# A change to a kernel

A Trainium2 kernel in raw Bass. Each change is traced through the code before it is run; then its result is given, and at the end why.

## The inputs

From the reference program:

~~~python
D_MODEL = 1024
BATCH = 1
SEQ = 256
DEPTH = 1
D_MIX = D_MODEL
HEAD_DIM = 64
SB_HEADS = 8
SB_WIDTH = SB_HEADS * HEAD_DIM
SG_HEADS = 8
SG_WIDTH = SG_HEADS * HEAD_DIM
D_IN = 3 * SB_WIDTH + 2 * SG_WIDTH
CHUNK = 128
Q_BLOCK = 128
N_GROUPS = 4
EXPERTS_PER_GROUP = 8
TOP_K = 2
D_EXPERT = 512
EPS = 1e-6
DA_HEADS = 4
DA_DIM = 64
NSA_HEADS = 8
NSA_GROUPS = 2
NSA_DIM = 64
NSA_CMP_BLOCK = 32
NSA_SEL_BLOCK = 64
NSA_TOPN = 16
NSA_WINDOW = 512
NSA_CMP_HIDDEN = 256
MEM_LEN = 256
CA_HEADS = 4
CA_DIM = 128
PEER_HEADS = 8
PEER_NKEYS = 128
PEER_EXPERTS = PEER_NKEYS * PEER_NKEYS
PEER_DKEY = 256
PEER_TOPK = 16
PEER_CHUNK = 128
DA_QK = DA_HEADS * 2 * DA_DIM
DA_V = DA_HEADS * 2 * DA_DIM
NSA_Q = NSA_HEADS * NSA_DIM
NSA_KV = 6 * NSA_GROUPS * NSA_DIM
NSA_G = NSA_HEADS * 3
IN_SIZES = (DA_QK, DA_QK, DA_V, NSA_Q, NSA_KV, NSA_G, D_MODEL, D_MODEL)
IN_TOTAL = DA_QK * 2 + DA_V + NSA_Q + NSA_KV + NSA_G + 2 * D_MODEL
_drawn_inputs = setup_inputs
def setup_inputs(seed=0):
    out = dict(first_inputs(seed))
    for name, value in second_inputs(seed + 1).items():
        if name != "x":
            out[name + "_2"] = value
    return out
def setup_inputs(seed=0):
    import zlib
    import numpy as np
    out = dict(_drawn_inputs(seed))
    spreads = {}
    factors = {'sg_norm_g': 4.612,
     'b_spatial': 3.265,
     'sb_out_norm_g': 3.105,
     'sg_out_norm_g': 3.976,
     'ffn_norm_g': 2.678,
     'b_router_group': 4.22,
     'b_router_expert': 4.327,
     'norm_mix_2': 4.17,
     'diff_subln_2': 5.756,
     'nsa_cmp_pos_2': 3.514,
     'nsa_ck_w1_2': 2.689,
     'nsa_ck_w2_2': 2.679,
     'norm_cross_2': 8.0,
     'norm_mem_2': 8.0,
     'norm_ffn_2': 45.961,
     'norm_final_2': 8.027}
    for name, (base, spread) in spreads.items():
        noise = np.random.default_rng([zlib.crc32(name.encode()), seed]).standard_normal(out[name].shape)
        drawn = base * np.exp(spread * noise) if base else spread * noise
        out[name] = __import__('jax').numpy.asarray(drawn.astype(out[name].dtype))
    for name, factor in factors.items():
        out[name] = (out[name] * factor).astype(out[name].dtype)
    return out
~~~

## The kernel

This version passes the check below. Parts that the changes do not touch are left out, as marked.

~~~python
from contextlib import ExitStack
import concourse.bass as bass
from concourse import mybir
F32 = mybir.dt.float32
U32 = mybir.dt.uint32
ALU = mybir.AluOpType
ACT = mybir.ActivationFunctionType
AX = mybir.AxisListType.X
EPS = 1e-6
SLOTS = 64
D = 1024
NC_CONST = dict(ident=128, tri=128, neg=128, m01=128, negu=128, neg1=128, one=128, dist=384, cmpb=128, cmpv=16,
                bd=512, esel=64, iota=128)
NC_SMALL = dict(g_attn=8, g_mix=8, g_ffn=8, g_nmix=8, g_sub=1, g_cross=8, g_mem=8, g_peer=8, bsp=8, pos=32,
                lam=256, rb=36)
NC_ROWS = dict(sg=512, fin1=1024)
class Queue:
    def __init__(self, sem):
        self.sem, self.n, self.items, self.seen = sem, 0, [], {}
    def wait(self, *tokens):
        for t in tokens:
            if t is None:
                continue
            sem, v = t
            if self.seen.get(id(sem), 0) < v:
                self.seen[id(sem)] = v
                self.items.append(lambda e, sem=sem, v=v: e.wait_ge(sem, v))
    def raw(self, f, *tokens):
        self.wait(*tokens)
        self.items.append(f)
    def do(self, f, *tokens):
        self.wait(*tokens)
        self.n += 1
        self.items.append(lambda e: f(e).then_inc(self.sem, 1))
        return (self.sem, self.n)
    def last(self):
        return (self.sem, self.n) if self.n else None
    def branch(self, sem, flag):
        q = Queue(sem)
        q.seen = dict(self.seen)
        self.items.append((flag, q.items))
        return q
def replay(e, items):
    for f in items:
        if isinstance(f, tuple):
            v = e.value_load(f[0], min_val=0, max_val=1)
            with e.If(v > 0):
                replay(e, f[1])
        else:
            f(e)
def program(nc, stage, x, const, small, rows, w_in, w_sp, w_out, w_r, w_gate, w_up, w_down, mem, w_in2, ck1, ck2,
            w_a, w_b, w_out2, w_cq, w_ckv, w_co, w_pq, subk, peer_u, peer_v, fin2, out):
    ctx = ExitStack()
    with ctx:
        def sb(name, shape, dt=F32):
            return ctx.enter_context(nc.sbuf_tensor(name, shape, dt))
        def sem(name):
            return ctx.enter_context(nc.semaphore(name))
        NR = 6
        AR = sb("AR", [128, 8 * 4096])
        Wk = sb("Wk", [128, 9200])
        Hs = sb("Hs", [128, 2 * D])
        XSs = sb("XSs", [128, 2 * D])
        NTs = sb("NTs", [128, 8 * 256])
        CO = sb("CO", [128, sum(NC_CONST.values())])
        SM = sb("SM", [128, sum(NC_SMALL.values())])
        RW = sb("RW", [128, sum(NC_ROWS.values())])
        ST = sb("ST", [128, 64])
        PSt = ctx.enter_context(nc.psum_tensor("PS", [128, 8 * 512], F32))
        def parts(t, widths):
            at, d = 0, {}
            for k, n in widths.items():
                d[k] = t[:, at:at + n]
                at += n
            return d
        co, sm, rw = parts(CO, NC_CONST), parts(SM, NC_SMALL), parts(RW, NC_ROWS)
        ident = co["ident"]
        H = Hs[:, :].rearrange("p (t d) -> p t d", t=2)
        XS = XSs[:, :].rearrange("p (t d) -> p t d", t=2)
        NT = NTs[:, :].rearrange("p (c t) -> p c t", c=8)
        def P(b, n=1):
            return PSt[:, b * 512:(b + n) * 512]
        pe, act, dve, pool = (Queue(sem(f"s_{n}")) for n in ("pe", "act", "dve", "pool"))
        sp = Queue(sem("s_sp"))
        qs = (pe, act, dve, pool)
        def bar():
            for a in qs:
                for b in qs:
                    a.wait(b.last())
        nload = [0]
        def load(q, dst, src, *tokens):
            nload[0] += 1
            s = sem(f"ld{nload[0]}")
            q.raw(lambda e: e.dma_start(dst, src).then_inc(s, 16), *tokens)
            return (s, 16)
        ring_sem = [sem(f"ring{i}") for i in range(NR)]
        ring_n, ring_free = [0], [[] for _ in range(NR)]
        def unit(src, shape_str, **kw):
            n = ring_n[0]
            ring_n[0] += 1
            s = n % NR
            npart = src.shape[0]
            cols = 1
            for z in src.shape[1:]:
                cols *= z
            dst = AR[0:npart, s * 4096:s * 4096 + cols]
            to = dst.rearrange("p (a n) -> p a n", a=src.shape[1]) if len(src.shape) == 3 else dst
            sp.raw(lambda e: e.dma_start(to, src).then_inc(ring_sem[s], 16), *ring_free[s])
            return dst.rearrange(shape_str, **kw), (ring_sem[s], 16 * (n // NR + 1)), s
        def done(slot, *tokens):
            ring_free[slot] = list(tokens)
        class Bump:
            def __init__(self, t, lo, hi):
                self.t, self.lo, self.at, self.hi = t, lo, lo, hi
            def __call__(self, n, s=None, p=128, **kw):
                a = self.t[0:p, self.at:self.at + n]
                self.at += n
                assert self.at <= self.hi, (self.at, self.hi)
                return a.rearrange(s, **kw) if s else a
            def reset(self):
                self.at = self.lo
        wk = Bump(Wk, 0, 9200)
        w2 = Bump(AR, NR * 4096, 8 * 4096)
        def mm(o, l, r, start, stop):
            return lambda e: e.matmul(o, l, r, start=start, stop=stop, skip_group_check=True)
        def tr(o, i, n=128):
            return lambda e: e.transpose(o, i, ident[0:n, 0:n])
        def bc(ap, shape):
            return ap.broadcast_to(shape)
        t_x = load(act, H, x.rearrange("(t p) d -> p t d", p=128))
# ... lines 131 to 133 left out
        for q in (pe, act, dve, pool):
            q.wait(t_x, t_co, t_sm, t_rw)
        def rstd(ss, n, width, *tokens):
            a = dve.do(lambda e: e.tensor_scalar(ss, ss, 1.0 / width, EPS, ALU.mult, ALU.add), *tokens)
            b = act.do(lambda e: e.activation(ss, ss, ACT.Sqrt), a)
            return dve.do(lambda e: e.reciprocal(ss, ss), b)
        def square_sum(src, junk, ss, *tokens):
            return act.do(lambda e: e.activation(junk, src, ACT.Square, accum_out=ss), *tokens)
# ... lines 142 to 162 left out
        def norm_turn(src, dst, gain):
            ts = [square_sum(src[:, tt, :], XS[:, tt, :], ST[:, tt:tt + 1]) for tt in range(2)]
            r = rstd(ST[:, 0:2], 2, D, *ts)
            for tt in range(2):
                t = dve.do(lambda e, tt=tt: e.tensor_scalar(XS[:, tt, :], src[:, tt, :], ST[:, tt:tt + 1], None, ALU.mult), r)
            turn_all(XS, dst, 8, lambda c: gain[:, c:c + 1], 0, True, t)
            bar()
        def proj(o, lhs, rhs, n, *tokens, q=pe):
            q.wait(*tokens)
            for c in range(n):
                f = mm(o, lhs(c), rhs(c), c == 0, c == n - 1)
                if c < n - 1:
                    q.raw(f)
                else:
                    return q.do(f)
        bank_free = [[] for _ in range(8)]
        def proj_turned(u, src, dst, banks, scale=None):
# ... lines 180 to 193 left out
        def proj_tokens(u, src, banks, evac, ncol=512, nchunk=8):
            w, tw, slot = u
            toks = []
            for tt in range(2):
                b = banks[tt]
                o = P(b)[:, 0:ncol]
                t = proj(o, lambda c: src[:, c, tt * 128:(tt + 1) * 128], lambda c: w[:, c, 0:ncol], nchunk, tw, *bank_free[b])
                k = evac(tt, o, t)
                bank_free[b] = [k]
                toks.append(k)
            done(slot, t)
            return toks
        def add_residual(srcs, units, nchunk):
            for j, u in enumerate(units):
                def evac(tt, o, t, j=j):
                    h = H[:, tt, j * 512:(j + 1) * 512]
                    return dve.do(lambda e: e.tensor_tensor(h, o, h, ALU.add), t)
                proj_tokens(u, srcs, [2 * j, 2 * j + 1], evac, nchunk=nchunk)
        def copy_out(dst):
            return lambda tt, o, t: act.do(lambda e: e.activation(dst[:, tt, :], o, ACT.Copy), t)
        def finish(src):
            bar()
            t = dve.do(lambda e: e.tensor_copy(XS, src)) if src is not None else dve.last()
            s = sem("s_out")
            sp.raw(lambda e: e.dma_start(out.rearrange("(t p) d -> p t d", p=128), XS).then_inc(s, 16), t)
            sp.raw(lambda e: e.wait_ge(s, 16))
        def emit():
            with nc.Block() as block:
                for q, reg in ((sp, block.sync), (pe, block.tensor), (act, block.scalar), (dve, block.vector),
                               (pool, block.gpsimd)):
                    @reg
                    def _(e, q=q):
                        replay(e, q.items)
        def w8(src, i):
            return unit(src[i], "p (c n) -> p c n", c=8)
        def mixers():
# ... lines 230 to 233 left out
            WS = wk(1024, "p (h t) -> p h t", h=8)
            MX = wk(2048, "p (t n) -> p t n", t=2)
            U1 = wk(1024, "p (t n) -> p t n", t=2)
            SP = w2(3072)
            T1 = w2(3072)
            VG = w2(1024, "p (t n) -> p t n", t=2)
# ... lines 240 to 243 left out
            def gelu_out(dst):
                return lambda tt, o, t: act.do(lambda e: e.activation(dst[:, tt, :], o, ACT.Gelu_apprx_tanh), t)
# ... lines 246 to 287 left out
            A = T1.rearrange("p (b h t) -> p b h t", b=3, h=8)
# ... lines 289 to 322 left out
        def experts():
# ... lines 324 to 326 left out
            WR = wk(288, "p (c n) -> p c n", c=8)
            LG = wk(72, "p (t n) -> p t n", t=2)
# ... lines 329 to 331 left out
            X8 = ctx.enter_context(nc.sbuf_tensor("X8", [128, 2, 2, 8], U32))
            XF = wk(32, "p (a t n) -> p a t n", a=2, t=2)
            OG = wk(8, "p (t n) -> p t n", t=2)
            OE = wk(32, "p (a t n) -> p a t n", a=2, t=2)
            EX = wk(64, "p (t n) -> p t n", t=2)
            CB = wk(64, "p (t n) -> p t n", t=2)
            SL = wk(64, "p (t n) -> p t n", t=2)
            FL = ctx.enter_context(nc.sbuf_tensor("FL", [128, 1], mybir.dt.int32))
# ... lines 340 to 345 left out
                def chain(f, q=dve):
                    nonlocal t
                    t = q.do(f, t)
# ... lines 349 to 391 left out
            RK = wk(64, "p (t n) -> p t n", t=2)
            CR = wk(64, "p (t n) -> p t n", t=2)
# ... lines 394 to 412 left out
            moe_rest(CR, FL[0:1, 0:1], t_flag)
            last_norm(rw["fin1"], H)
            bar()
            dve.wait(load(act, rw["fin1"], fin2))
        def moe_slots(CB, RK, t_rk):
            XG = w2(4096, "p (b c n) -> p b c n", b=2, c=8)
            PG = wk(1024, "p (b t n) -> p b t n", b=2, t=2)
            PC = wk(1024, "p (b t n) -> p b t n", b=2, t=2)
            HP = wk(1024, "p (b n) -> p b n", b=2)
            SG = w2(512, "p (b n) -> p b n", b=2)
            HM = w2(512, "p (b n) -> p b n", b=2)
            YS = w2(1024, "p (b n) -> p b n", b=2)
# ... lines 425 to 428 left out
            def prep(g):
                b = g % 2
                for tt in range(2):
                    pg = PG[:, b, tt, :].rearrange("p (e s) -> p e s", e=4)
                    pc = PC[:, b, tt, :].rearrange("p (e s) -> p e s", e=4)
                    rk = bc(RK[:, tt, 4 * g:4 * g + 4].unsqueeze(2), [128, 4, 64])
                    cb = bc(CB[:, tt, 4 * g:4 * g + 4].unsqueeze(2), [128, 4, 64])
                    t = dve.do(lambda e, pg=pg, rk=rk: e.tensor_tensor(pg, slot, rk, ALU.is_equal), t_rk, pg_free[b])
                    t2 = dve.do(lambda e, pg=pg, pc=pc, cb=cb: e.tensor_tensor(pc, pg, cb, ALU.mult), t, pc_free[b])
                pg_tok[g], pc_tok[g] = t, t2
                xg_tok[g] = []
# ... lines 440 to 455 left out
            def scatter(ex):
                b = ex % 2
                for tt in range(2):
                    for j in range(2):
                        r = slice(64 * j, 64 * j + 64)
                        t = pe.do(mm(P(2 * tt + j), HP[r, b, 256 + tt * 128:384 + tt * 128], YS[r, b, :], ex == 0, ex == 31),
                                  ys_tok[ex])
                ys_free[b] = hp_free[b] = t
# ... lines 464 to 467 left out
            for ex in range(32):
# ... lines 469 to 474 left out
                G = P(4 + b)
# ... lines 476 to 508 left out
        def moe_rest(CR, flag, t_flag):
            for q in (pe, act, dve, sp):
                q.wait(t_flag)
            fp, fa, fd, fs = (q.branch(sem(f"f_{n}"), flag) for n, q in (("pe", pe), ("act", act), ("dve", dve), ("sp", sp)))
            fs.wait(*(q.last() for q in qs), *(t for f in ring_free for t in f))
            SG = w2(1024, "p (t n) -> p t n", t=2)
            HM = w2(1024, "p (t n) -> p t n", t=2)
            HT = w2(1024, "p (t c n) -> p t c n", t=2, c=4)
            sems = [sem(f"f_ld{i}") for i in range(NR)]
            slot_free = [None] * NR
            free = {b: None for b in range(4, 8)}
            def weights(n, src, c):
                s = n % NR
                dst = AR[:, s * 4096:(s + 1) * 4096]
                fs.raw(lambda e: e.dma_start(dst, src.rearrange("(p c) n -> p (c n)", c=c)).then_inc(sems[s], 16), slot_free[s])
                return dst.rearrange("p (c n) -> p c n", c=c), (sems[s], 16 * (n // NR + 1)), s
            for ex in range(32):
                g, tg, sg_ = weights(3 * ex, w_gate[ex], 8)
                u, tu, su_ = weights(3 * ex + 1, w_up[ex], 8)
                d, td, sd_ = weights(3 * ex + 2, w_down[ex], 4)
                hm = []
                for tt in range(2):
                    x8 = lambda c: NT[:, c, tt * 128:tt * 128 + 128]
                    a = proj(P(4 + 2 * tt), x8, lambda c: g[:, c, :], 8, tg, free[4 + 2 * tt], q=fp)
                    b = proj(P(5 + 2 * tt), x8, lambda c: u[:, c, :], 8, tu, free[5 + 2 * tt], q=fp)
                    s = fa.do(lambda e, tt=tt: e.activation(SG[:, tt, :], P(4 + 2 * tt), ACT.Silu), a)
                    h = fd.do(lambda e, tt=tt, ex=ex: e.scalar_tensor_tensor(
                        HM[:, tt, :], SG[:, tt, :], CR[:, tt, ex:ex + 1], P(5 + 2 * tt), ALU.mult, ALU.mult), s, b)
                    hm.append(h)
                    free[5 + 2 * tt] = h
                slot_free[sg_], slot_free[su_] = a, b
                for tt in range(2):
                    for c in range(4):
                        t = fp.do(tr(P(4 + 2 * tt)[:, c * 128:(c + 1) * 128], HM[:, tt, c::4]), hm[tt])
                    k = fa.do(lambda e, tt=tt: e.activation(HT[:, tt, :, :], P(4 + 2 * tt).rearrange("p (c n) -> p c n", c=4),
                                                            ACT.Copy), t)
                    free[4 + 2 * tt] = k
                    for j in range(2):
                        for c in range(4):
                            t = fp.do(mm(P(2 * tt + j), HT[:, tt, c, :], d[:, c, j * 512:(j + 1) * 512],
                                         ex == 0 and c == 0, ex == 31 and c == 3), k, td)
                slot_free[sd_] = t
            for tt in range(2):
                for j in range(2):
                    h = H[:, tt, j * 512:(j + 1) * 512]
                    fd.do(lambda e, h=h, b=2 * tt + j: e.tensor_tensor(h, P(b), h, ALU.add), t)
            for q in (fp, fa, fd, fs):
                q.wait(fp.last(), fa.last(), fd.last())
        def last_norm(gain, dst):
            ts = [square_sum(H[:, tt, :], XS[:, tt, :], ST[:, tt:tt + 1]) for tt in range(2)]
            r = rstd(ST[:, 0:2], 2, D, *ts)
            for tt in range(2):
                dve.do(lambda e, tt=tt: e.scalar_tensor_tensor(dst[:, tt, :], H[:, tt, :], ST[:, tt:tt + 1], gain,
                                                               ALU.mult, ALU.mult), r)
        def mixers2():
# ... lines 564 to 568 left out
            VA = wk(1024, "p (t n) -> p t n", t=2)
            OAT = wk(1024, "p (m t) -> p m t", m=4)
            OBT = wk(1024, "p (m t) -> p m t", m=4)
            S = wk(4 * 384, "p (i n) -> p i n", i=4)
            PT = wk(4 * 384, "p (i n) -> p i n", i=4)
            VB = wk(560, "p (t n) -> p t n", t=2)
# ... lines 575 to 608 left out
            def turn_map(i, *tokens):
                b = 2 + turn_bank[0] % 2
                turn_bank[0] += 1
                for j in range(3):
                    t = pe.do(tr(P(b)[:, j * 128:(j + 1) * 128], S[:, i % 4, j * 128:(j + 1) * 128]), *tokens, *bank_free[b])
                s_free[i % 4] = [t]
                k = act.do(lambda e: e.activation(PT[:, i % 4, :], P(b)[:, 0:384], ACT.Copy), t, *pt_free[i % 4])
                bank_free[b] = [k]
                return k
# ... lines 618 to 660 left out
            GT = w2(48, "p (t n) -> p t n", t=2)
            act.do(lambda e: e.activation(GT, VB[:, :, 256:280], ACT.Sigmoid))
            KP = w2(512, "p (g c l) -> p g c l", g=2, c=8)
            HID = w2(64, "p (b h n) -> p b h n", b=2, h=2)
            CK2 = w2(256, "p (b h n) -> p b h n", b=2, h=2)
            KCT = w2(8)
            VC = w2(128, p=8)
            BDV = w2(512, p=64)
            SC = w2(128, "p (t h c) -> p t h c", t=2, h=8)
            CS = w2(64, "p (k t h) -> p k t h", k=4, t=2)
            PCT = w2(256, p=64)
# ... lines 672 to 705 left out
            def chain(f, q=dve):
                nonlocal t
                t = q.do(f, t)
# ... lines 709 to 752 left out
            SGA = w2(2048, "p (t n) -> p t n", t=2)
            SGB = w2(2048, "p (t n) -> p t n", t=2)
            for j in range(4):
                dst = (SGA, SGB)[j // 2]
                def evac(tt, o, t, dst=dst, j=j):
                    return act.do(lambda e: e.activation(dst[:, tt, (j % 2) * 512:(j % 2) * 512 + 512], o, ACT.Sigmoid), t)
# ... lines 759 to 779 left out
        def cross():
            wk.reset()
            w2.reset()
            MT = w2(2048, "p (c t) -> p c t", c=8)
            MM = w2(2048, "p (t d) -> p t d", t=2)
            t = load(act, MM, mem.rearrange("(t p) d -> p t d", p=128), dve.last(), pe.last(), pool.last())
            act.wait(t)
            dve.wait(t)
            norm_turn(MM, MT, sm["g_mem"])
            norm_turn(H, NT, sm["g_cross"])
            qT = wk(1024, "p (m t) -> p m t", m=4)
            kT = wk(1024, "p (m t) -> p m t", m=4)
            V = wk(1024, "p (t n) -> p t n", t=2)
            OT = wk(1024, "p (m t) -> p m t", m=4)
# ... lines 794 to 799 left out
            S = w2(2048, "p (t h n) -> p t h n", t=2, h=4)
            PT = w2(2048, "p (m h n) -> p m h n", m=2, h=4)
# ... lines 802 to 838 left out
        def peer():
            wk.reset()
            w2.reset()
            norm_turn(H, NT, sm["g_peer"])
            RG = wk(8192)
            b1 = Bump(Wk, 0, 8192)
            I1T, I2T, GTT = wk(256), wk(256), wk(256)
            SK = b1(2048, "p (a n) -> p a n", a=16)
            QP = b1(1024, "p (a t) -> p a t", a=4)
            TS = b1(512, "p (a k) -> p a k", a=32)
            TF = b1(512, "p (a k) -> p a k", a=32)
            TIi = b1(512, "p (a k) -> p a k", a=32).bitcast(U32)
            BS = b1(256, "p (a k) -> p a k", a=16)
            BJ = b1(256, "p (a k) -> p a k", a=16).bitcast(U32)
            BA = b1(256, "p (a k) -> p a k", a=16).bitcast(U32)
            BF = b1(512, "p (c a k) -> p c a k", c=2, a=16)
            BG = b1(256, "p (a k) -> p a k", a=16)
            II = b1(512, "p (c t n) -> p c t n", c=2, t=2)
            gs = b1(32, "p (k a) -> p k a", k=2)
            S = w2(4096, "p (a n) -> p a n", a=32)
            CA = w2(4096, "p (a n) -> p a n", a=16)
            t_sk = load(act, SK, subk.rearrange("p (a n) -> p a n", a=16), dve.last(), pe.last(), pool.last())
            qp_free = [[] for _ in range(4)]
            for ui in range(4):
                w, tw, slot = w8(w_pq, ui)
                for m in range(4):
                    hc = ui * 4 + m
                    b = hc % 4
                    o = P(b)[:, 0:256]
                    t = proj(o, lambda c: w[:, c, m * 128:(m + 1) * 128], lambda c: NT[:, c, :], 8, tw, *bank_free[b])
                    k = act.do(lambda e, m=m, o=o: e.activation(QP[:, m, :], o, ACT.Copy), t, *qp_free[m])
                    bank_free[b] = [k]
                    b = 4 + hc % 4
# ... lines 872 to 878 left out
                done(slot, t)
            bar()
            def top16(src, vals, idx, n):
                for a in range(n):
                    t = dve.do(lambda e, a=a: e.max(vals[:, a, 0:8], src[:, a, :]))
                dve.wait(t)
                for a in range(n):
                    t = dve.do(lambda e, a=a: e.max_index(idx[:, a, 0:8], vals[:, a, 0:8], src[:, a, :]))
                dve.wait(t)
                for a in range(n):
                    t = dve.do(lambda e, a=a: e.match_replace(src[:, a, :], vals[:, a, 0:8], src[:, a, :], -3e38))
                dve.wait(t)
                for a in range(n):
                    t = dve.do(lambda e, a=a: e.max(vals[:, a, 8:16], src[:, a, :]))
                dve.wait(t)
                for a in range(n):
                    t = dve.do(lambda e, a=a: e.max_index(idx[:, a, 8:16], vals[:, a, 8:16], src[:, a, :]))
                dve.wait(t)
            top16(S, TS, TIi, 32)
            t = dve.do(lambda e: e.tensor_copy(TF, TIi))
            ts5 = TS.rearrange("p (t h c) k -> p t h c k", t=2, c=2)
            for tt in range(2):
                v = CA.rearrange("p (t h) (a b) -> p t h a b", t=2, a=16)[:, tt]
                t = dve.do(lambda e, v=v, tt=tt: e.tensor_tensor(v, bc(ts5[:, tt, :, 0, :].unsqueeze(3), [128, 8, 16, 16]),
                                                                 bc(ts5[:, tt, :, 1, :].unsqueeze(2), [128, 8, 16, 16]), ALU.add), t)
            dve.wait(t)
            top16(CA, BS, BJ, 16)
            def chain(f, q=dve):
                nonlocal t
                t = q.do(f, t)
            chain(lambda e: e.tensor_tensor(BG, BS, bc(BS[:, :, 0:1], [128, 16, 16]), ALU.subtract))
            chain(lambda e: e.activation(BG, BG, ACT.Exp), act)
            chain(lambda e: e.tensor_reduce(gs[:, 0, :], BG, AX, ALU.add))
            chain(lambda e: e.reciprocal(gs[:, 1, :], gs[:, 0, :]))
            chain(lambda e: e.tensor_tensor(BG, BG, bc(gs[:, 1, :].unsqueeze(2), [128, 16, 16]), ALU.mult))
            chain(lambda e: e.tensor_scalar(BA, BJ, 4, None, ALU.logical_shift_right))
            chain(lambda e: e.tensor_copy(BF[:, 0], BA))
            chain(lambda e: e.tensor_scalar(BA, BJ, 15, None, ALU.bitwise_and))
            chain(lambda e: e.tensor_copy(BF[:, 1], BA))
            tf5 = TF.rearrange("p (t h c) k -> p t h c k", t=2, c=2)
            EQ = S.rearrange("p (z a) n -> p z (a n)", z=2)
            for c in range(2):
                for tt in range(2):
                    q = EQ[:, tt, :].rearrange("p (h k a) -> p h k a", h=8, k=16)
                    bf = BF[:, c].rearrange("p (t h) k -> p t h k", t=2)[:, tt]
                    chain(lambda e, q=q, bf=bf: e.tensor_tensor(q, bc(bf.unsqueeze(3), [128, 8, 16, 16]),
                                                                bc(co["iota"][:, 0:16].unsqueeze(1).unsqueeze(1), [128, 8, 16, 16]),
                                                                ALU.is_equal))
                    chain(lambda e, q=q, tt=tt, c=c: e.tensor_tensor(q, q, bc(tf5[:, tt, :, c, :].unsqueeze(2), [128, 8, 16, 16]),
                                                                     ALU.mult))
                    chain(lambda e, q=q, tt=tt, c=c: e.tensor_reduce(II[:, c, tt, :].rearrange("p (h k) -> p h k", h=8), q, AX,
                                                                     ALU.add))
            bg = BG.rearrange("p (t h) k -> p t (h k)", t=2)
            for n, (src, dst) in enumerate(((II[:, 0], I1T), (II[:, 1], I2T), (bg, GTT))):
                for tt in range(2):
                    t1 = pe.do(tr(P(n)[:, tt * 128:tt * 128 + 128], src[:, tt, :]), t)
                act.do(lambda e, n=n, dst=dst: e.activation(dst, P(n)[:, 0:256], ACT.Copy), t1)
            bar()
            C = AR[:, :].rearrange("p (t n) -> p t n", t=256)
            OA = XSs[:, 0:1024].rearrange("p (b k n) -> p b k n", b=2, k=4)
            OB = XSs[:, 1024:2048].rearrange("p (b k n) -> p b k n", b=2, k=4)
            io = co["iota"]
            oh_free, pf = [None, None], [None] * 4
            for g in range(64):
                b = g % 2
                for k in range(4):
                    tok = g * 4 + k
                    ta = dve.do(lambda e, b=b, k=k, tok=tok: e.tensor_scalar(OA[:, b, k, :], io, I1T[:, tok:tok + 1],
                                                                            GTT[:, tok:tok + 1], ALU.is_equal, ALU.mult), oh_free[b])
                    tb = pool.do(lambda e, b=b, k=k, tok=tok: e.tensor_scalar(OB[:, b, k, :], io, I2T[:, tok:tok + 1], None,
                                                                             ALU.is_equal), oh_free[b])
                pb = 4 + g % 4
                for k in range(4):
                    t = pe.do(mm(P(pb)[:, k * 128:k * 128 + 128], OA[:, b, k, :], OB[:, b, k, :], True, True), ta, tb, pf[g % 4])
                oh_free[b] = t
                pf[g % 4] = act.do(lambda e, g=g, pb=pb: e.activation(C[:, 4 * g:4 * g + 4, :],
                                                                     P(pb).rearrange("p (k n) -> p k n", k=4), ACT.Copy), t)
            t_c = act.last()
            first = [dve.last(), pe.last(), act.last()]
            UR = RG[:, 0:4096].rearrange("p (b c n) -> p b c n", b=4, c=8)
            VR = RG[:, 4096:8192].rearrange("p (b n) -> p b n", b=4)
            us, vs = [sem(f"us{i}") for i in range(4)], [sem(f"vs{i}") for i in range(4)]
            GE = XSs[:, 0:512].rearrange("p (b n) -> p b n", b=2)
            WT = XSs[:, 512:1024].rearrange("p (b n) -> p b n", b=2)
            u_free = [first] * 4
            v_free = [first] * 4
            s_tok, w_tok = {}, {}
            ge_free, wt_free, sf = [None] * 2, [None] * 2, [pf[i] for i in range(4)]
            dve.wait(t_c)
            def stage1(i):
                s = i % 4
                sp.raw(lambda e: e.dma_start(UR[:, s], peer_u[i].rearrange("p (c n) -> p c n", c=8)).then_inc(us[s], 16), *u_free[s])
                sp.raw(lambda e: e.dma_start(VR[:, s], peer_v[:, i, :]).then_inc(vs[s], 16), *v_free[s])
                o = P(4 + s)[:, 0:256]
                t = proj(o, lambda c: UR[:, s, c, :], lambda c: NT[:, c, :], 8, (us[s], 16 * (i // 4 + 1)), sf[s])
                u_free[s] = [t]
                b = i % 2
                a = act.do(lambda e: e.activation(GE[:, b, :], o, ACT.Gelu), t, ge_free[b], oh_free[0], oh_free[1])
                sf[s] = a
                w = dve.do(lambda e: e.tensor_tensor(WT[:, b, :], GE[:, b, :], C[:, :, i], ALU.mult), a, wt_free[b])
                ge_free[b] = w
                w_tok[i] = w
            def stage2(i):
                s, b = i % 4, i % 2
                for tt in range(2):
                    for j in range(2):
                        t = pe.do(mm(P(2 * tt + j), WT[:, b, tt * 128:tt * 128 + 128], VR[:, s, j * 512:j * 512 + 512],
                                     i == 0, i == 127), w_tok[i], (vs[s], 16 * (i // 4 + 1)))
                v_free[s] = [t]
                wt_free[b] = t
            for i in range(128):
                stage1(i)
# ... lines 991 to 993 left out
            bar()
            for tt in range(2):
                for j in range(2):
                    h = H[:, tt, j * 512:(j + 1) * 512]
                    dve.do(lambda e, h=h, b=2 * tt + j: e.tensor_tensor(h, P(b), h, ALU.add))
            bar()
            last_norm(rw["fin1"], XS)
        for n, f in enumerate((mixers, experts, mixers2, cross, peer)):
            f()
            if stage == n + 1 and stage < 5:
# ... lines 1004 to 1041 left out
    def pc(v):
        return v.reshape(128, -1)
    def tile(v):
        return np.broadcast_to(v.reshape(1, -1), (128, v.size))
# ... lines 1046 to 1052 left out
    rows = dict(sg=tile(f["sg_norm_g"][0]), fin1=tile(f["final_norm_g"]))
    def units(w):
        return np.ascontiguousarray(w.reshape(128, 8, -1, 512).transpose(2, 0, 1, 3)).reshape(-1, 128, 4096)
# ... lines 1056 to 1069 left out
        rows=np.concatenate([rows[k] for k in NC_ROWS], 1),
# ... lines 1071 to 1077 left out
        peer_u=f["peer_u_2"][0].reshape(128, 128, 128, 8).transpose(1, 2, 3, 0).reshape(128, 128, 1024),
        peer_v=f["peer_v_2"][0].reshape(128, 128, 1024),
    )
    return {k: np.ascontiguousarray(v) for k, v in a.items()}
STAGE = 5
def kernel(**inputs):
# ... lines 1084 to 1088 left out
    for name, a in layout(inputs).items():
        arrays[f"in_{name}"] = a
        args[name] = nc.dram_tensor(f"in_{name}", a.shape, mybir.dt.from_np(a.dtype), kind="ExternalInput").ap()
    args["out"] = nc.dram_tensor("out_0", (256, D), F32, kind="ExternalOutput").ap()
# ... lines 1093 to 1096 left out
~~~

## The check

Each version is built for the chip and then run in the instruction-level simulator with its race detector on. The run must end, and the outputs must be finite and agree with the reference within bounds. A version can fail by a data race, a semaphore race, a deadlock, NaN or inf, wrong values, a read of memory that it has not written, or a refusal by the build. The simulator fills memory that was never written with NaN and refuses most reads of bytes that still belong to an earlier tile.

## Change 1, to the kernel above

~~~diff
--- before.py
+++ after.py
@@ -2,6 +2,7 @@
 import concourse.bass as bass
 from concourse import mybir
 F32 = mybir.dt.float32
+F32R = mybir.dt.float32r
 U32 = mybir.dt.uint32
 ALU = mybir.AluOpType
 ACT = mybir.ActivationFunctionType
@@ -52,8 +53,13 @@
             w_a, w_b, w_out2, w_cq, w_ckv, w_co, w_pq, subk, peer_u, peer_v, fin2, out):
     ctx = ExitStack()
     with ctx:
+        place = {}
         def sb(name, shape, dt=F32):
-            return ctx.enter_context(nc.sbuf_tensor(name, shape, dt))
+            t = ctx.enter_context(nc.sbuf_tensor(name, shape, dt))
+            place[name] = nc.sbuf_base - 4 * shape[1]
+            return t
+        def rounded(name, over, at, n):
+            return nc.alloc_sbuf_tensor_at(name, [128, n], F32R, offset=place[over] + 4 * at)
         def sem(name):
             return ctx.enter_context(nc.semaphore(name))
         NR = 6
@@ -413,7 +419,6 @@
             moe_rest(CR, FL[0:1, 0:1], t_flag)
             last_norm(rw["fin1"], H)
             bar()
-            dve.wait(load(act, rw["fin1"], fin2))
         def moe_slots(CB, RK, t_rk):
             XG = w2(4096, "p (b c n) -> p b c n", b=2, c=8)
             PG = wk(1024, "p (b t n) -> p b t n", b=2, t=2)
@@ -840,8 +845,8 @@
             wk.reset()
             w2.reset()
             norm_turn(H, NT, sm["g_peer"])
-            RG = wk(8192)
             b1 = Bump(Wk, 0, 8192)
+            wk(8192)
             I1T, I2T, GTT = wk(256), wk(256), wk(256)
             SK = b1(2048, "p (a n) -> p a n", a=16)
             QP = b1(1024, "p (a t) -> p a t", a=4)
@@ -857,8 +862,28 @@
             gs = b1(32, "p (k a) -> p k a", k=2)
             S = w2(4096, "p (a n) -> p a n", a=32)
             CA = w2(4096, "p (a n) -> p a n", a=16)
+            XHt, XLt = rounded("XH", "XSs", 0, 2048), rounded("XL", "NTs", 0, 2048)
+            XH, XL = (v[:, :].rearrange("p (c t) -> p c t", c=8) for v in (XHt, XLt))
+            t_xh = act.do(lambda e: e.activation(XHt[:, :], NTs[:, :], ACT.Copy))
             t_sk = load(act, SK, subk.rearrange("p (a n) -> p a n", a=16), dve.last(), pe.last(), pool.last())
+            def top16(src, vals, idx, rows):
+                for k in (0, 8):
+                    for a in rows:
+                        t = dve.do(lambda e, a=a: e.max(vals[:, a, k:k + 8], src[:, a, :]))
+                    dve.wait(t)
+                    for a in rows:
+                        t = dve.do(lambda e, a=a: e.max_index(idx[:, a, k:k + 8], vals[:, a, k:k + 8], src[:, a, :]))
+                    dve.wait(t)
+                    if k == 0:
+                        for a in rows:
+                            t = dve.do(lambda e, a=a: e.match_replace(src[:, a, :], vals[:, a, 0:8], src[:, a, :], -3e38))
+                        dve.wait(t)
+            def chain(f, q=dve):
+                nonlocal t
+                t = q.do(f, t)
             qp_free = [[] for _ in range(4)]
+            by_tt = lambda v: v.rearrange("p (t h) k -> p t h k", t=2)
+            tsv, tfv = (v.rearrange("p (t h c) k -> p t h c k", t=2, c=2) for v in (TS, TF))
             for ui in range(4):
                 w, tw, slot = w8(w_pq, ui)
                 for m in range(4):
@@ -868,6 +893,7 @@
                     t = proj(o, lambda c: w[:, c, m * 128:(m + 1) * 128], lambda c: NT[:, c, :], 8, tw, *bank_free[b])
                     k = act.do(lambda e, m=m, o=o: e.activation(QP[:, m, :], o, ACT.Copy), t, *qp_free[m])
                     bank_free[b] = [k]
+                    t_nt = t
                     b = 4 + hc % 4
                     for tt in range(2):
                         t2 = pe.do(mm(P(b)[:, tt * 128:tt * 128 + 128], QP[:, m, tt * 128:tt * 128 + 128], SK[:, hc, :], True, True),
@@ -876,67 +902,74 @@
                     v = S.rearrange("p (t a) n -> p t a n", t=2)[:, :, hc, :]
                     k = act.do(lambda e, v=v, b=b: e.activation(v, P(b)[:, 0:256].rearrange("p (t n) -> p t n", t=2), ACT.Copy), t2)
                     bank_free[b] = [k]
-                done(slot, t)
-            bar()
-            def top16(src, vals, idx, n):
-                for a in range(n):
-                    t = dve.do(lambda e, a=a: e.max(vals[:, a, 0:8], src[:, a, :]))
+                done(slot, t_nt)
+                dve.wait(k)
+                top16(S, TS, TIi, [tt * 16 + 4 * ui + m for tt in range(2) for m in range(4)])
+                hs = slice(2 * ui, 2 * ui + 2)
+                rows = [tt * 8 + h for tt in range(2) for h in (2 * ui, 2 * ui + 1)]
+                for tt in range(2):
+                    r = slice(tt * 16 + 4 * ui, tt * 16 + 4 * ui + 4)
+                    dve.do(lambda e, r=r: e.tensor_copy(TF[:, r, :], TIi[:, r, :]))
+                    v = CA[:, tt * 8 + 2 * ui:tt * 8 + 2 * ui + 2, :].rearrange("p h (a b) -> p h a b", a=16)
+                    t = dve.do(lambda e, v=v, tt=tt, hs=hs: e.tensor_tensor(
+                        v, bc(tsv[:, tt, hs, 0, :].unsqueeze(3), [128, 2, 16, 16]),
+                        bc(tsv[:, tt, hs, 1, :].unsqueeze(2), [128, 2, 16, 16]), ALU.add))
                 dve.wait(t)
-                for a in range(n):
-                    t = dve.do(lambda e, a=a: e.max_index(idx[:, a, 0:8], vals[:, a, 0:8], src[:, a, :]))
-                dve.wait(t)
-                for a in range(n):
-                    t = dve.do(lambda e, a=a: e.match_replace(src[:, a, :], vals[:, a, 0:8], src[:, a, :], -3e38))
-                dve.wait(t)
-                for a in range(n):
-                    t = dve.do(lambda e, a=a: e.max(vals[:, a, 8:16], src[:, a, :]))
-                dve.wait(t)
-                for a in range(n):
-                    t = dve.do(lambda e, a=a: e.max_index(idx[:, a, 8:16], vals[:, a, 8:16], src[:, a, :]))
-                dve.wait(t)
-            top16(S, TS, TIi, 32)
-            t = dve.do(lambda e: e.tensor_copy(TF, TIi))
-            ts5 = TS.rearrange("p (t h c) k -> p t h c k", t=2, c=2)
-            for tt in range(2):
-                v = CA.rearrange("p (t h) (a b) -> p t h a b", t=2, a=16)[:, tt]
-                t = dve.do(lambda e, v=v, tt=tt: e.tensor_tensor(v, bc(ts5[:, tt, :, 0, :].unsqueeze(3), [128, 8, 16, 16]),
-                                                                 bc(ts5[:, tt, :, 1, :].unsqueeze(2), [128, 8, 16, 16]), ALU.add), t)
-            dve.wait(t)
-            top16(CA, BS, BJ, 16)
-            def chain(f, q=dve):
-                nonlocal t
-                t = q.do(f, t)
+                top16(CA, BS, BJ, rows)
+                bj, ba = by_tt(BJ)[:, :, hs, :], by_tt(BA)[:, :, hs, :]
+                for c, (n, op) in enumerate(((4, ALU.logical_shift_right), (15, ALU.bitwise_and))):
+                    bf = by_tt(BF[:, c])[:, :, hs, :]
+                    chain(lambda e, ba=ba, bj=bj, n=n, op=op: e.tensor_scalar(ba, bj, n, None, op))
+                    chain(lambda e, bf=bf, ba=ba: e.tensor_copy(bf, ba))
+                for c in range(2):
+                    for f in range(3):
+                        for tt in range(2):
+                            q = CA[:, tt * 8 + 2 * ui:tt * 8 + 2 * ui + 2, :].rearrange("p h (k a) -> p h k a", k=16)
+                            if f == 0:
+                                bf = BF[:, c, tt * 8 + 2 * ui:tt * 8 + 2 * ui + 2, :]
+                                k = dve.do(lambda e, q=q, bf=bf: e.tensor_tensor(
+                                    q, bc(bf.unsqueeze(3), [128, 2, 16, 16]),
+                                    bc(co["iota"][:, 0:16].unsqueeze(1).unsqueeze(1), [128, 2, 16, 16]), ALU.is_equal), t)
+                            elif f == 1:
+                                k = dve.do(lambda e, q=q, tt=tt, c=c, hs=hs: e.tensor_tensor(
+                                    q, q, bc(tfv[:, tt, hs, c, :].unsqueeze(2), [128, 2, 16, 16]), ALU.mult), t)
+                            else:
+                                ii = II[:, c, tt, 32 * ui:32 * ui + 32].rearrange("p (h k) -> p h k", h=2)
+                                k = dve.do(lambda e, q=q, ii=ii: e.tensor_reduce(ii, q, AX, ALU.add), t)
+                        t = k
+            t_xl = pool.do(lambda e: e.tensor_tensor(XLt[:, :], NTs[:, :], XHt[:, :].bitcast(F32), ALU.subtract), t_nt, t_xh)
             chain(lambda e: e.tensor_tensor(BG, BS, bc(BS[:, :, 0:1], [128, 16, 16]), ALU.subtract))
             chain(lambda e: e.activation(BG, BG, ACT.Exp), act)
             chain(lambda e: e.tensor_reduce(gs[:, 0, :], BG, AX, ALU.add))
             chain(lambda e: e.reciprocal(gs[:, 1, :], gs[:, 0, :]))
             chain(lambda e: e.tensor_tensor(BG, BG, bc(gs[:, 1, :].unsqueeze(2), [128, 16, 16]), ALU.mult))
-            chain(lambda e: e.tensor_scalar(BA, BJ, 4, None, ALU.logical_shift_right))
-            chain(lambda e: e.tensor_copy(BF[:, 0], BA))
-            chain(lambda e: e.tensor_scalar(BA, BJ, 15, None, ALU.bitwise_and))
-            chain(lambda e: e.tensor_copy(BF[:, 1], BA))
-            tf5 = TF.rearrange("p (t h c) k -> p t h c k", t=2, c=2)
-            EQ = S.rearrange("p (z a) n -> p z (a n)", z=2)
-            for c in range(2):
-                for tt in range(2):
-                    q = EQ[:, tt, :].rearrange("p (h k a) -> p h k a", h=8, k=16)
-                    bf = BF[:, c].rearrange("p (t h) k -> p t h k", t=2)[:, tt]
-                    chain(lambda e, q=q, bf=bf: e.tensor_tensor(q, bc(bf.unsqueeze(3), [128, 8, 16, 16]),
-                                                                bc(co["iota"][:, 0:16].unsqueeze(1).unsqueeze(1), [128, 8, 16, 16]),
-                                                                ALU.is_equal))
-                    chain(lambda e, q=q, tt=tt, c=c: e.tensor_tensor(q, q, bc(tf5[:, tt, :, c, :].unsqueeze(2), [128, 8, 16, 16]),
-                                                                     ALU.mult))
-                    chain(lambda e, q=q, tt=tt, c=c: e.tensor_reduce(II[:, c, tt, :].rearrange("p (h k) -> p h k", h=8), q, AX,
-                                                                     ALU.add))
             bg = BG.rearrange("p (t h) k -> p t (h k)", t=2)
             for n, (src, dst) in enumerate(((II[:, 0], I1T), (II[:, 1], I2T), (bg, GTT))):
                 for tt in range(2):
                     t1 = pe.do(tr(P(n)[:, tt * 128:tt * 128 + 128], src[:, tt, :]), t)
                 act.do(lambda e, n=n, dst=dst: e.activation(dst, P(n)[:, 0:256], ACT.Copy), t1)
             bar()
+            UR = Wk[:, 0:3072].rearrange("p (b n) -> p b n", b=3)
+            VR = Wk[:, 3072:6144].rearrange("p (b n) -> p b n", b=3)
+            ULt, VLt = rounded("UL", "Wk", 0, 3072), rounded("VL", "Wk", 3072, 3072)
+            UHt, VHt = rounded("UH", "Wk", 6144, 2048), rounded("VH", "CO", 0, 2048)
+            WHt, WLt = rounded("WH", "RW", 0, 512), rounded("WL", "RW", 512, 512)
+            UL, VL = (v[:, :].rearrange("p (b n) -> p b n", b=3) for v in (ULt, VLt))
+            UH, VH = (v[:, :].rearrange("p (b n) -> p b n", b=2) for v in (UHt, VHt))
+            WH, WL = (v[:, :].rearrange("p (b n) -> p b n", b=2) for v in (WHt, WLt))
+            GE = Wk[:, 8192:8704].rearrange("p (b n) -> p b n", b=2)
+            us, vs = [sem(f"us{i}") for i in range(3)], [sem(f"vs{i}") for i in range(3)]
+            s1, s2 = {}, {}
+            def fetch(i):
+                s = i % 3
+                sp.raw(lambda e: e.dma_start(UR[:, s], peer_u[i]).then_inc(us[s], 16), s1.get(i - 3))
+                sp.raw(lambda e: e.dma_start(VR[:, s], peer_v[:, i, :]).then_inc(vs[s], 16), s2.get(i - 3))
+            sp.wait(*(q.last() for q in qs))
+            for i in range(3):
+                fetch(i)
             C = AR[:, :].rearrange("p (t n) -> p t n", t=256)
-            OA = XSs[:, 0:1024].rearrange("p (b k n) -> p b k n", b=2, k=4)
-            OB = XSs[:, 1024:2048].rearrange("p (b k n) -> p b k n", b=2, k=4)
+            OA = Wk[:, 6144:7168].rearrange("p (b k n) -> p b k n", b=2, k=4)
+            OB = Wk[:, 7168:8192].rearrange("p (b k n) -> p b k n", b=2, k=4)
             io = co["iota"]
             oh_free, pf = [None, None], [None] * 4
             for g in range(64):
@@ -945,59 +978,73 @@
                     tok = g * 4 + k
                     ta = dve.do(lambda e, b=b, k=k, tok=tok: e.tensor_scalar(OA[:, b, k, :], io, I1T[:, tok:tok + 1],
                                                                             GTT[:, tok:tok + 1], ALU.is_equal, ALU.mult), oh_free[b])
-                    tb = pool.do(lambda e, b=b, k=k, tok=tok: e.tensor_scalar(OB[:, b, k, :], io, I2T[:, tok:tok + 1], None,
-                                                                             ALU.is_equal), oh_free[b])
+                for k in range(4):
+                    tok = g * 4 + k
+                    q = pool if k == 3 else dve
+                    tb = q.do(lambda e, b=b, k=k, tok=tok: e.tensor_scalar(OB[:, b, k, :], io, I2T[:, tok:tok + 1], None,
+                                                                          ALU.is_equal), oh_free[b])
                 pb = 4 + g % 4
                 for k in range(4):
-                    t = pe.do(mm(P(pb)[:, k * 128:k * 128 + 128], OA[:, b, k, :], OB[:, b, k, :], True, True), ta, tb, pf[g % 4])
+                    t = pe.do(mm(P(pb)[:, k * 128:k * 128 + 128], OA[:, b, k, :], OB[:, b, k, :], True, True), dve.last(), tb,
+                              pf[g % 4])
                 oh_free[b] = t
                 pf[g % 4] = act.do(lambda e, g=g, pb=pb: e.activation(C[:, 4 * g:4 * g + 4, :],
                                                                      P(pb).rearrange("p (k n) -> p k n", k=4), ACT.Copy), t)
             t_c = act.last()
-            first = [dve.last(), pe.last(), act.last()]
-            UR = RG[:, 0:4096].rearrange("p (b c n) -> p b c n", b=4, c=8)
-            VR = RG[:, 4096:8192].rearrange("p (b n) -> p b n", b=4)
-            us, vs = [sem(f"us{i}") for i in range(4)], [sem(f"vs{i}") for i in range(4)]
-            GE = XSs[:, 0:512].rearrange("p (b n) -> p b n", b=2)
-            WT = XSs[:, 512:1024].rearrange("p (b n) -> p b n", b=2)
-            u_free = [first] * 4
-            v_free = [first] * 4
-            s_tok, w_tok = {}, {}
-            ge_free, wt_free, sf = [None] * 2, [None] * 2, [pf[i] for i in range(4)]
-            dve.wait(t_c)
+            act.wait(pe.last(), dve.last(), pool.last())
+            dve.wait(t_c, pe.last(), pool.last())
+            def split(raw, high, low, arrived, high_free):
+                a = act.do(lambda e: e.activation(high, raw, ACT.Copy), arrived, high_free)
+                return dve.do(lambda e: e.tensor_tensor(low, raw, high.bitcast(F32), ALU.subtract), a, arrived)
+            def three(o, lh, ll, rh, rl, first, last, inc):
+                pe.raw(mm(o, lh, rh, first, False))
+                pe.raw(mm(o, lh, rl, False, False))
+                f = mm(o, ll, rh, False, last)
+                return pe.do(f) if inc else pe.raw(f)
+            u_tok, v_tok, w_tok, sf = {}, {}, {}, {}
+            def split_u(i):
+                u_tok[i] = split(UR[:, i % 3], UH[:, i % 2], UL[:, i % 3], (us[i % 3], 16 * (i // 3 + 1)), s1.get(i - 2))
             def stage1(i):
-                s = i % 4
-                sp.raw(lambda e: e.dma_start(UR[:, s], peer_u[i].rearrange("p (c n) -> p c n", c=8)).then_inc(us[s], 16), *u_free[s])
-                sp.raw(lambda e: e.dma_start(VR[:, s], peer_v[:, i, :]).then_inc(vs[s], 16), *v_free[s])
-                o = P(4 + s)[:, 0:256]
-                t = proj(o, lambda c: UR[:, s, c, :], lambda c: NT[:, c, :], 8, (us[s], 16 * (i // 4 + 1)), sf[s])
-                u_free[s] = [t]
+                o = P(4 + i % 4)[:, 0:256]
+                pe.wait(u_tok[i], t_xl, sf.get(i - 4), *pf)
+                for c in range(8):
+                    cs = slice(c * 128, c * 128 + 128)
+                    s1[i] = three(o, UH[:, i % 2, cs], UL[:, i % 3, cs], XH[:, c, :], XL[:, c, :], c == 0, c == 7, c == 7)
+                v_tok[i] = split(VR[:, i % 3], VH[:, i % 2], VL[:, i % 3], (vs[i % 3], 16 * (i // 3 + 1)), s2.get(i - 2))
                 b = i % 2
-                a = act.do(lambda e: e.activation(GE[:, b, :], o, ACT.Gelu), t, ge_free[b], oh_free[0], oh_free[1])
-                sf[s] = a
-                w = dve.do(lambda e: e.tensor_tensor(WT[:, b, :], GE[:, b, :], C[:, :, i], ALU.mult), a, wt_free[b])
-                ge_free[b] = w
-                w_tok[i] = w
+                g = GE[:, b, :]
+                sf[i] = act.do(lambda e: e.activation(g, o, ACT.Gelu), s1[i], w_tok.get(i - 2))
+                t = dve.do(lambda e: e.tensor_tensor(g, g, C[:, :, i], ALU.mult), sf[i])
+                t = act.do(lambda e: e.activation(WH[:, b, :], g, ACT.Copy), t, s2.get(i - 2))
+                w_tok[i] = dve.do(lambda e: e.tensor_tensor(WL[:, b, :], g, WH[:, b, :].bitcast(F32), ALU.subtract), t)
             def stage2(i):
-                s, b = i % 4, i % 2
+                b = i % 2
+                pe.wait(w_tok[i], v_tok[i])
                 for tt in range(2):
+                    ts_ = slice(tt * 128, tt * 128 + 128)
                     for j in range(2):
-                        t = pe.do(mm(P(2 * tt + j), WT[:, b, tt * 128:tt * 128 + 128], VR[:, s, j * 512:j * 512 + 512],
-                                     i == 0, i == 127), w_tok[i], (vs[s], 16 * (i // 4 + 1)))
-                v_free[s] = [t]
-                wt_free[b] = t
+                        js = slice(j * 512, j * 512 + 512)
+                        s2[i] = three(P(2 * tt + j), WH[:, b, ts_], WL[:, b, ts_], VH[:, b, js], VL[:, i % 3, js], i == 0, i == 127,
+                                      tt == 1 and j == 1)
+                if i + 3 < 128:
+                    fetch(i + 3)
+            split_u(0)
             for i in range(128):
+                if i < 127:
+                    split_u(i + 1)
                 stage1(i)
                 if i:
                     stage2(i - 1)
             stage2(127)
+            t_f = load(act, UR[:, 0], fin2, s1[127], s2[127])
             bar()
             for tt in range(2):
                 for j in range(2):
                     h = H[:, tt, j * 512:(j + 1) * 512]
                     dve.do(lambda e, h=h, b=2 * tt + j: e.tensor_tensor(h, P(b), h, ALU.add))
             bar()
-            last_norm(rw["fin1"], XS)
+            dve.wait(t_f)
+            last_norm(UR[:, 0], XS)
         for n, f in enumerate((mixers, experts, mixers2, cross, peer)):
             f()
             if stage == n + 1 and stage < 5:
~~~

### Trace

1. The hunks in order.
   - `F32R`, `place` and `rounded(...)`: float32r tensors laid over existing SBUF tensors.
   - `experts`: the reload of `rw["fin1"]` with `fin2` is gone.
   - `peer` allocation: `RG` becomes a bare `wk(8192)`. `XHt` lies over `XSs` and `XLt` over `NTs`. `top16` is rewritten with a loop over `k` and a `rows` list.
   - `w_pq` loop: top-16, candidate sums, shifts and index selection run once per `ui`, on `S`, `TS`, `TIi`, `TF`, `CA`, `BS`, `BJ`, `BA`, `BF`, `II`.
   - Streaming phase: three slots `UR`/`VR`, splits `UH`/`UL`, `VH`/`VL`, `WH`/`WL`, semaphores `us`/`vs` of length 3, `fetch`.
   - One-hots move to `Wk[:, 6144:8192]`, and three of four `OB` go to `dve`.
   - `stage1`/`stage2` use three matmuls per product. The final gain is loaded into `UR[:, 0]`.

2. Spaces. The `b1` sum is 2048 + 1024 + 3*512 + 3*256 + 512 + 256 + 512 + 32 = 6688, under 8192. `I1T, I2T, GTT` are at 8192 to 8960, under 9200. `UR` is 0:3072, `VR` 3072:6144, `OA`/`OB` 6144:8192, `UH` 6144:8192, `GE` 8192:8704. `VH` covers `CO` 0:2048. The constants before `iota` sum to 2000, so `VH` overwrites `iota` columns 0 to 47. Is `iota` still read? Only the one-hots read it, and `act.wait(pe.last(), dve.last(), pool.last())` precedes every write of `VH`, `UH` and `GE`. `WH`/`WL` take `RW` 0:1024 of 1536. These overlays close.

3. `XL` over `NTs`: the pool subtraction reads `NTs` and `XHt` and writes the bytes of `NTs` in place, element for element. It waits `t_nt`, the last projection that reads `NT`, and `t_xh`, the activation that reads it. PE waits `t_xl` in `stage1`. `XHt` overwrites `XSs` after the `bar()` at the end of `norm_turn`. Ordered.

4. The pipeline. `fetch(0..2)` runs with no slot waits after `sp.wait(*(q.last() for q in qs))`. `stage2(i)` calls `fetch(i + 3)`, which waits `s1[i]` and `s2[i]`, both already set. For i = 0, slot 0 is refilled for unit 3, and `split_u(3)` waits `us[0]` at 16*(3//3+1) = 32. Two loads on one semaphore are separated by `s1[0]`, so they cannot be mixed. In iteration 5, `split_u(6)` needs `fetch(6)`, queued in `stage2(3)` in iteration 4. No cycle. For unit 127, slot 1, the value is 16*43 = 688, and unit 127 is the 43rd load of slot 1. It agrees. `UH[:, i % 2]` is guarded by `s1.get(i - 2)`, `GE` by `w_tok.get(i - 2)`, and `WH` by `s2.get(i - 2)`.

5. One-hots. The matmul waits `dve.last()`, which covers four `OA` and three `OB`, and `tb` from the pool for the fourth. `oh_free[b]` guards reuse. Closed.

6. Final gain: `t_f` writes `UR[:, 0]` after `s1[127]` and `s2[127]`. The last slot-0 unit, 126, is earlier on PE, and its DVE split precedes its PE read. `dve.wait(t_f)` comes before `last_norm`. Closed.

7. Per-`ui` rows. `dve.wait(k)` takes the activation that copies scores for m = 3. For ui = 1 the rows are 4..7 and 20..23, which match `"p (t a) n"` with a = hc. Candidate rows are 2, 3, 10, 11. The three-step selection sets `t = k` after both `tt`, so each step waits for both of the previous one.

8. `top16` itself. Which columns does each pass address? The line is `dve.do(lambda e, a=a: e.max(vals[:, a, k:k + 8], src[:, a, :]))`. The default argument binds `a` at definition, but `k` stays a free variable of the enclosing `top16` call. `do` only appends `lambda e: f(e).then_inc(self.sem, 1)`. The body of `f` runs in `replay`, called by `emit`, after the whole program has been recorded.

9. By then the cell for `k` in each `top16` call holds its last value, 8. The test `if k == 0` ran eagerly, so one `match_replace` per row is recorded. The stream for ui = 0, row 0 is therefore:
   - `max` into `TS[:, 0, 8:16]`
   - `max_index` into `TIi[:, 0, 8:16]`
   - `match_replace` with `TS[:, 0, 0:8]`
   - `max` into `TS[:, 0, 8:16]` again
   - `max_index` into `TIi[:, 0, 8:16]` again

   The replaced code wrote `0:8` and `8:16` as literals. Could another line write columns 0:8? No printed line writes `TS`, `TIi`, `BS` or `BJ` outside `top16`, and the removed code was the only such writer.

10. Where does it lead? `TS` is at `Wk` 3072:3584. In `cross`, `qT`, `kT`, `V` and `OT` are drawn in turn from `wk.reset()`, so `OT` lies at 3072:4096 and `TS` columns 0:8 hold old attention output. `match_replace` looks for those values in `S` rather than for the top eight. The second `max` then normally finds the same top eight again. `CA` is built from half stale and half repeated values. `top16(CA, BS, BJ, rows)` has the same flaw: `BS[:, :, 0:8]` and `BJ[:, :, 0:8]` are never computed.

11. The softmax subtracts `BS[:, :, 0:1]`, a stale value, and eight of sixteen weights per head come from stale data. Stale `BJ` and `TIi` bits read as integers give indices that mostly match nothing in `iota`, so `II` is wrong. The expert choice and `GTT` are wrong for every token and head on every schedule.

12. Which form shows first? These are raw SBUF tensors, and `top16` has a `dve.wait(t)` between its dependent passes, so nothing races there. `Wk` was used by the four earlier phases. `TS` bytes are certainly written. `TIi` and `BS` lie at 4096:4864, where `mixers2` puts at least 6704 columns including `S`, `PT` and `VB`, so they were very likely written too. Uninitialised NaN is therefore unlikely. `exp` of a top sum minus a stale value overflows only for a difference above about 88. That is possible but not shown, because the exact `mixers2` layout is left out. The result should be finite and wrong. With `norm_ffn_2` scaled by 45.961, the expert contribution should be visible in the output.

13. Weighing. The streaming rewrite, overlays and semaphores close. Float32r legality and `nc.sbuf_base` are builder matters that no printed line contradicts. The late binding of `k` in `top16` is certain. The forecast is wrong values, with NaN or inf from the stale `BS` as the lesser alternative.

Verdict before the run: it gives wrong values (chance of passing: 4 in 100).

### Result

The version produced NaN or inf.

~~~text
NonfiniteError: dt.float32@Wk_set+5888:[[9200, 128], [1, 256]]_acted has 16384 nonfinite elements, 50%
~~~

## Trying a fix

Steps 8 and 9 found the fault. `Wk` plus 5888, 256 wide, is `BG`: its `Exp` output is 50% nonfinite, eight of sixteen columns, as step 11's stale `BS` allows. Each recorded `max` and `max_index` must bind its own `k`; no other printed lambda shows the slip.

~~~diff
--- before.py
+++ after.py
@@ -870,8 +870,8 @@
                 for k in (0, 8):
                     for a in rows:
-                        t = dve.do(lambda e, a=a: e.max(vals[:, a, k:k + 8], src[:, a, :]))
+                        t = dve.do(lambda e, a=a, k=k: e.max(vals[:, a, k:k + 8], src[:, a, :]))
                     dve.wait(t)
                     for a in rows:
-                        t = dve.do(lambda e, a=a: e.max_index(idx[:, a, k:k + 8], vals[:, a, k:k + 8], src[:, a, :]))
+                        t = dve.do(lambda e, a=a, k=k: e.max_index(idx[:, a, k:k + 8], vals[:, a, k:k + 8], src[:, a, :]))
                     dve.wait(t)
                     if k == 0:
~~~

The first pass now writes columns 0:8 and the second 8:16, so `BS[:, :, 0:1]` is the maximum and every exponent is at most zero. No space, token or count changes. The streaming phase lies after the failed instruction and has not yet run: its float32r matmuls, the overlays on `CO` and `RW` and the three-slot loads could hide a second fault. Their printed waits and offsets close, so a pass is likely. Chance of passing: 88 in 100.

The patched version passed the check.

The run confirms the `k=k` bindings, and the streaming phase passed in it with them; the patched version was not run on a chip. The patch cures the fault: the recorded instructions now address columns 0:8 and then 8:16. It adds no wait and gives up no overlap and no part of the change. The printed code shows no other place to mend. The message prints only the share of 50%; that the nonfinite half is eight of the sixteen columns in each row is likely, not printed.

## Why change 1 failed

The rule is Python closure binding, seen in the code: a recorded lambda reads a free variable when `replay` calls it, while a default argument is fixed when the lambda is made. Before the change the column bounds were literals, and `a` was bound as a default. A chip would run the same recorded instructions and compute from stale columns, so it would be harmed (not run).

The trace in hindsight. Steps 8 to 11 reached the cause. Step 12 chose the wrong form: "The result should be finite and wrong." It granted that `exp` of a top sum minus a stale value overflows above about 88, then left that aside without weighing magnitudes.

The printed code gave a hint the other way. `norm_ffn_2` is multiplied by 45.961. If that is the gain behind `sm["g_peer"]`, whose layout line is left out, it enlarges `NT` and hence the scores. `BS` takes sums of two such scores. The subtraction of `BS[:, :, 0:1]` was the guard on the exponent, and step 11 had already found it stale. As the result shows, the nonfinite output of this `Exp` fails the run before any comparison of outputs. The message does not say whether it was inf or NaN; inf from the lost bound is the likely reading. The exact stale values cannot be computed from the printed lines, but the lost bound could be seen.

Step 11 is wrong in a detail: the low four bits of a stale `BJ`, taken by `ALU.bitwise_and` with 15, always match one of the `iota` values 0 to 15. Only the shifted part can fail to match in that selection, and the picked index is wrong either way.

Step 2 is also wrong that only the one-hots read `iota`: the selection in the `w_pq` loop reads `co["iota"][:, 0:16]`. It does no harm, because those reads come before the `bar()` that precedes every write of `VH`. The patched version's pass agrees with steps 3 to 7 on the orders and overlays they traced.

To carry over. When recorded lambdas are moved into a Python loop, check that each variable they use which the loop changes before `replay` is fixed for each recording: by a default argument, or by a function call that gives the lambda its own local, as `fetch(i)` and `split(...)` do. If the missing write feeds the maximum subtracted before `ACT.Exp`, weigh inf ahead of finite wrong values, with the input scaling in hand.
